# A change to a kernel

A Trainium2 kernel in raw Bass. Each change is traced through the code before it is run; then its result is given, and at the end why.

## The inputs

From the reference program:

~~~python
D_MODEL = 1024
BATCH = 1
SEQ = 512
DEPTH = 1
POOL_WIDTH = D_MODEL // 2
POOL_GROUPS = 4
POOL_GROUP_WIDTH = POOL_WIDTH // POOL_GROUPS
POOL_WINDOWS = (2, 4, 8, 16)
CONV_WIDTH = D_MODEL // 2
CONV_KERNEL = 31
N_BRANCHES = 2
IN_WIDTH = POOL_WIDTH + 2 * CONV_WIDTH + N_BRANCHES * D_MODEL
PEER_HEADS = 8
PEER_KEY_DIM = 256
PEER_HALF_DIM = PEER_KEY_DIM // 2
N_KEYS = 128
N_EXPERTS = N_KEYS * N_KEYS
PEER_TOPK_HALF = 16
PEER_TOPK = 16
PEER_CHUNK = 128
N_MOD = 6
EPS = 1e-6
HEAD_DIM = 64
N_DIFF_HEADS = (D_MODEL // 2) // (2 * HEAD_DIM)
N_DIL_HEADS = (D_MODEL // 2) // HEAD_DIM
DIFF_WIDTH = N_DIFF_HEADS * 2 * HEAD_DIM
DIL_WIDTH = N_DIL_HEADS * HEAD_DIM
MIX_WIDTH = DIFF_WIDTH + DIL_WIDTH
D_FF = 256 * ((8 * D_MODEL // 3 + 255) // 256)
DILATED_CONFIGS = ((128, 1), (512, 4), (2048, 16))
NUM_BUCKETS = 32
MAX_DISTANCE = 2048
N_BIAS_COLS = 2 * N_DIFF_HEADS + N_DIL_HEADS
Q_BLOCK = 128
_drawn_inputs = setup_inputs
def setup_inputs(seed=0):
    out = dict(first_inputs(seed))
    for name, value in second_inputs(seed + 1).items():
        if name != "x":
            out[name + "_2"] = value
    return out
def setup_inputs(seed=0):
    import zlib
    import numpy as np
    out = dict(_drawn_inputs(seed))
    spreads = {}
    factors = {'ada_b': 4.127,
     'norm1_g': 4.018,
     'b_in': 8.0,
     'pool_scale': 5.26,
     'dw_bias': 21.537,
     'conv_ln_g': 13.855,
     'conv_ln_b': 60.373,
     'norm2_g': 10.03,
     'lambda_q1_2': 2.762,
     'lambda_k2_2': 7.878,
     'ffn2_norm_2': 3.183}
    for name, (base, spread) in spreads.items():
        noise = np.random.default_rng([zlib.crc32(name.encode()), seed]).standard_normal(out[name].shape)
        drawn = base * np.exp(spread * noise) if base else spread * noise
        out[name] = __import__('jax').numpy.asarray(drawn.astype(out[name].dtype))
    for name, factor in factors.items():
        out[name] = (out[name] * factor).astype(out[name].dtype)
    return out
~~~

## The kernel

This version passes the check below. Parts that the changes do not touch are left out, as marked.

~~~python
import math
from contextlib import ExitStack
from itertools import cycle
import numpy as np
import concourse.bass as bass
from concourse import mybir
F32 = mybir.dt.float32
F32R = mybir.dt.float32r
U32 = mybir.dt.uint32
ALU = mybir.AluOpType
ACT = mybir.ActivationFunctionType
AX_X = mybir.AxisListType.X
P = 128
S = 512
D = 1024
KT = D // P
TT = S // P
POOL_WINDOWS = (2, 4, 8, 16)
PAD_POOL = 16
CONV_K = 31
PAD_CONV = CONV_K - 1
CW = 512
CT = CW // P
# ... lines 24 to 33 left out
DIFF_HEADS = 4
# ... lines 35 to 40 left out
SLAB = 8
RAW_SLOTS = 6
SPLIT_SLOTS = 3
GELU_SLOTS = 4
UP_PER_HEAD = 5
KEPT_BACK = 68
BIAS_HEAD = 2
BIAS_PARTS = 8
BLOCKS_PER_GROUP = 2
GROUPS_PER_TILE = SLAB // BLOCKS_PER_GROUP
# ... lines 51 to 56 stand in the diff
G_TILES = 4
G_SLOTS = 3
CHUNK = 32
# ... lines 60 to 70 left out
N_COLS = _n
class Lane:
    def __init__(self, engine):
        self.engine, self.seen = engine, {}
    def wait_ge(self, sem, value):
        if value > self.seen.get(sem.name, 0):
            self.seen[sem.name] = value
            self.engine.wait_ge(sem, value)
# ... lines 79 to 82 left out
def program(nc, t, ctx):
    def sb(name, shape, dt=F32, stack=ctx):
        return stack.enter_context(nc.sbuf_tensor(name, shape, dt))
    sm = {}
# ... lines 87 to 103 stand in the diff
               "mapped turn_mm turned value_mm o_out sub_sq sub_mm sub_var sub_root sub_inv sub_out o_hi o_lo o_lo_pool x_att x_out")
    banks = [ctx.enter_context(nc.psum_tensor(f"bank{i}", [P, S], F32)) for i in range(8)]
    ident = sb("ident", [P, P])
    ones = sb("ones", [P, P])
    iota128 = sb("iota128", [P, P])
    iota16 = sb("iota16", [P, TOPK])
    cols = sb("cols", [P, N_COLS])
    window_fix = sb("window_fix", [P, CT, PAD_POOL])
    mod = sb("mod", [P, 48])
    c_act = sb("c_act", [P, KT])
    gain1 = sb("gain1", [P, KT])
# ... lines 115 to 119 left out
    h_hi = sb("h_hi", [P, KT, S], F32R)
    h_lo = sb("h_lo", [P, KT, S], F32R)
    tmp = sb("tmp", [P, 4, S])
    spare = sb("spare", [P, 3 * S])
    sq = spare[:, 0:2 * S].rearrange("p (a s) -> p a s", a=2)
# ... lines 125 to 128 left out
    sq_sum = sb("sq_sum", [P, S])
    raw = sb("raw", [P, RAW_SLOTS, SLAB * P])
    w_hi = sb("w_hi", [P, SPLIT_SLOTS, SLAB * P], F32R)
    w_lo = sb("w_lo", [P, SPLIT_SLOTS, SLAB * P], F32R)
    mix = ExitStack()
# ... lines 134 to 149 stand in the diff
    rows = sb("rows", [P, ROWS, D], stack=peer)
    h_tok = sb("h_tok", [P, D], stack=peer)
    y_tok = sb("y_tok", [P, D], stack=peer)
# ... lines 153 to 189 left out
    bias = sb("bias", [P, 4, S], stack=att)
    mult = sb("mult", [P, S], stack=att)
# ... lines 192 to 200 left out
    def col(name, k, w=1):
        base, width = COLS[name]
        assert k + w <= width
        return cols[:, base + k:base + k + w]
    def modc(part, k, w=1):
        return mod[:, part * KT + k:part * KT + k + w]
    stream, slab_of = [], {}
    def plan(name, slabs, key=None):
        for n in slabs:
# ... lines 210 to 227 stand in the diff
        plan("expert_u", range(UP_PER_HEAD * h, UP_PER_HEAD * (h + 1)), "up")
    plan("expert_u", range(UP_PER_HEAD * HEADS, KEPT_BACK + 1), "up")
    tile_order = list(range(KEPT_BACK, EXPERT_TILES)) + list(range(KEPT_BACK))
# ... lines 231 to 241 left out
    raw_of = [i for i, s in enumerate(stream) if s[1]]
    n_slabs = len(raw_of)
    w_of = {i: k for k, i in enumerate(raw_of)}
    on_pool = set(range(slab_of["query", 1], slab_of["up", UP_PER_HEAD * HEADS + 2]))
    lo_event, raw_free, n_ada, n_lo = {}, {}, 0, {"w_lo_dve": 0, "w_lo_pool": 0}
    for i in range(len(stream)):
        if i in w_of:
# ... lines 249 to 260 stand in the diff
        return sm["blocks"], end_of[slab_of[f"ffn_down{f}", 0] - 1] + FT * (n + 1)
    b_out_done = 16 * 2 * BIAS_PARTS
    chunks = DENSE // CHUNK
    def chunks_out(lane):
        lane.wait_ge(sm["chunk_out0"], 16 * chunks // 2)
        lane.wait_ge(sm["chunk_out1"], 16 * chunks // 2)
    def tensor_program():
        te = nc.tensor
        pe = Lane(te)
        emptied = {}
        def claim(turn, key, n, sem, value):
            b = next(turn)
            if b in emptied:
                pe.wait_ge(*emptied[b])
            emptied[b] = (sem, value)
            banks_of[key, n] = banks[b]
            return banks[b]
        def three(out, a_hi, a_lo, b_hi, b_lo, start, stop):
            te.matmul(out, a_hi, b_hi, start=start, stop=False)
            te.matmul(out, a_hi, b_lo, start=False, stop=False)
            te.matmul(out, a_lo, b_hi, start=False, stop=stop).then_inc(sm["blocks"], 1)
        def project(k, bank, a_hi, a_lo, tiles, ready, first=0, tokens=S):
            pe.wait_ge(*lo_event[k])
            for j, kt in enumerate(tiles):
                pe.wait_ge(*ready(kt))
                cut = slice((first + j) * P, (first + j + 1) * P)
                three(bank[:, 0:tokens], w_hi[:, k % SPLIT_SLOTS, cut], w_lo[:, k % SPLIT_SLOTS, cut], a_hi[:, kt, 0:tokens],
                      a_lo[:, kt, 0:tokens], j == 0, j == len(tiles) - 1)
        def project_both(k, bank_a, bank_b, a_hi, a_lo, ready):
            for kt in range(KT):
                pe.wait_ge(*ready(kt))
                for kk, bank in ((k, bank_a), (k + 1, bank_b)):
                    pe.wait_ge(*lo_event[kk])
# ... lines 294 to 303 stand in the diff
        def norm_ones(n):
            bank = claim(turn, "norm", n, sm["norm_root"], n + 1)
            if n == 0:
                pe.wait_ge(sm["square_add"], KT - 1)
            else:
                pe.wait_ge(sm["square_last"], n)
# ... lines 310 to 353 stand in the diff
            project(slab_of["up", b], claim(turn, "up", b, sm["gelu"], b + 1), h_hi, h_lo, range(KT), h_ready(KT), tokens=DENSE)
        def head_scores(h):
            pe.wait_ge(sm["keys_in"], 16)
# ... lines 357 to 363 left out
        def last_tokens():
            pe.wait_ge(sm["h_tok"], 1)
            for half in range(2):
                bank = claim(main, "h_tok", half, sm["h_tok"], half + 2)
                for j in range(KT // 2):
                    kt = half * KT // 2 + j
# ... lines 370 to 372 left out
        project_both(slab_of["query", 0], claim(main, "query", 0, sm["q_out"], 1), claim(main, "query", 1, sm["q_out"], 2),
# ... lines 374 to 379 stand in the diff
                for n in (2 * h + 2, 2 * h + 3):
                    project(slab_of["query", n], claim(main, "query", n, sm["q_out"], n + 1), h_hi, h_lo, range(KT), h_ready(KT))
# ... lines 382 to 405 left out
        for _ in range(KT):
            next(rest_of_up)
        for n, src in enumerate((sel_s, sel_i[:, 0], sel_i[:, 1])):
# ... lines 409 to 422 left out
        for _ in rest_of_up:
# ... lines 424 to 439 left out
        turn = cycle(range(8))
# ... lines 441 to 473 left out
        for half in range(2):
# ... lines 475 to 552 left out
        turn = cycle(range(8))
# ... lines 554 to 562 left out
    def scalar_program():
        se = nc.scalar
        ac = Lane(se)
        next_hi = [0]
        def ahead(u):
            while next_hi[0] < min(u + SPLIT_SLOTS, n_slabs):
                k = next_hi[0]
                next_hi[0] += 1
                i = raw_of[k]
                ac.wait_ge(sm[f"raw_in{i % RAW_SLOTS}"], 16 * (i // RAW_SLOTS + 1))
                if k >= SPLIT_SLOTS:
                    ac.wait_ge(sm["blocks"], end_of[k - SPLIT_SLOTS])
                se.copy(w_hi[:, k % SPLIT_SLOTS, :], raw[:, i % RAW_SLOTS, :]).then_inc(sm["w_hi"], 1)
        def square(n, k, scale=1.0):
# ... lines 577 to 582 left out
        def ring(n, k):
# ... lines 584 to 586 left out
            else:
                before = KT - 1 + (n - 1) * (KT - 2)
                if k > 2:
                    ac.wait_ge(sm["square_add"], before + k - 2)
                else:
                    ac.wait_ge(sm["square_add"], before)
                    ac.wait_ge(sm["square_last"], n - 1)
        def norm_root(n, out, bias=eps):
# ... lines 595 to 621 stand in the diff
                ac.wait_ge(sm["glu"], c)
            ac.wait_ge(*done_slab("in", 4 + 2 * c))
            se.activation(a_val[:], banks_of["a", c][:], ACT.Identity, bias=col("b_in", CT + c)).then_inc(sm["a_out"], 1)
# ... lines 625 to 634 stand in the diff
                ac.wait_ge(sm["square_add"], KT - 1)
# ... lines 636 to 656 stand in the diff
            ahead(slab_of["out", n])
            ac.wait_ge(sm["x_mix"], n + 1)
# ... lines 659 to 686 left out
        for half in range(2):
# ... lines 688 to 772 left out
            ac.wait_ge(sm["blocks"], end_of[slab_of["down", tile_order[-1]]] - 2 * (DT - tt) + 1)
# ... lines 774 to 811 left out
        for half in range(2):
# ... lines 813 to 894 left out
    def vector_program():
        ve = nc.vector
# ... lines 897 to 918 stand in the diff
                    k = w_of[i]
# ... lines 920 to 931 stand in the diff
            v.wait_ge(sm["norm_root"], n + 1)
            ve.reciprocal(out[:], out[:]).then_inc(sm["norm_inv"], 1)
        def last_square(n):
# ... lines 935 to 942 stand in the diff
                        v.wait_ge(sm["h_lo_pool"], len([i for i in range(k - 3) if i % 3 == 2]))
                ve.scalar_tensor_tensor(tmp[:, k % 4, :], x[:, k, :], gain(k), rstd[:], ALU.mult, ALU.mult).then_inc(sm["scaled"], 1)
            rest_of = lambda k: len([i for i in range(k + 1) if not (pool_part and i % 3 == 2)])
            scale(0)
            for k in range(KT):
                if k + 1 < KT:
                    scale(k + 1)
                if pool_part and k % 3 == 2:
                    continue
                v.wait_ge(sm["h_hi"], h_hi_before[j] + k + 1)
                if shift is None:
                    ve.tensor_tensor(h_lo[:, k, :], tmp[:, k % 4, :], h_hi[:, k, :].bitcast(F32), ALU.subtract).then_inc(sm["h_lo"], 1)
                else:
                    ve.scalar_tensor_tensor(h_lo[:, k, :], tmp[:, k % 4, :], shift(k), h_hi[:, k, :].bitcast(F32), ALU.add,
                                            ALU.subtract).then_inc(sm["h_lo"], 1)
# ... lines 958 to 976 stand in the diff
                    for c in pair:
                        tap, src, acc = col("dw_kernel", c * CONV_K + j), glu[:, c, j:j + S], conv[:, c, :]
                        if j == 0:
                            v.wait_ge(sm["glu"], c + 1)
                            v.wait_ge(sm["pads"], 3)
                            ve.tensor_scalar(acc, src, tap, col("dw_bias", c), ALU.mult, ALU.add).then_inc(sm[f"tap{c}"], 1)
                        else:
# ... lines 984 to 1033 stand in the diff
            if c:
                ln_rest(c - 1)
        ln_rest(CT - 1)
        def merged_rest(n):
# ... lines 1038 to 1070 stand in the diff
        def best_sixteen(scores, values, places, n):
            base = n_route[0]
# ... lines 1073 to 1087 left out
        for h in range(HEADS):
# ... lines 1089 to 1121 left out
            for half in range(2):
                v.wait_ge(sm["route"], base + 6 + half)
                ve.tensor_reduce(sel_i[:, half, :, h, :], hits[half], AX_X, ALU.add).then_inc(sm["route"], 1)
            v.wait_ge(sm["route"], base + 9)
# ... lines 1126 to 1131 stand in the diff
        e_ = cand[:].rearrange("p t a b -> p (t a b)")[:, 0:TT * HEADS * TOPK].rearrange("p (g k) -> p g k", k=TOPK)
        v.wait_ge(sm["route"], n_route[0])
        ve.tensor_tensor(e_, values, best, ALU.subtract).then_inc(sm["soft_e"], 1)
# ... lines 1135 to 1139 left out
        ve.tensor_tensor(values, e_, soft[:].unsqueeze(2).to_broadcast([P, TT * HEADS, TOPK]), ALU.mult).then_inc(sm["gated"], 1)
# ... lines 1141 to 1206 left out
        for tt in range(DT):
# ... lines 1208 to 1214 stand in the diff
        for dt in range(KT):
            v.wait_ge(sm["y_turn"], dt + 1)
            ve.scalar_tensor_tensor(x[:, dt, :], banks_of["y_turn", dt][:], modc(5, dt), x[:, dt, :], ALU.mult, ALU.add).then_inc(sm["x_peer"], 1)
# ... lines 1218 to 1349 left out
            ve.tensor_tensor(x[:, n, :], banks_of["out2", n][:], x[:, n, :], ALU.add).then_inc(sm["x_att"], 1)
# ... lines 1351 to 1357 left out
    def pool_program():
        ge = nc.gpsimd
        po = Lane(ge)
        next_lo = [k for k in range(n_slabs) if k in on_pool]
        def ahead(u):
            while next_lo and next_lo[0] < u + SPLIT_SLOTS:
                k = next_lo.pop(0)
                po.wait_ge(sm["w_hi"], k + 1)
# ... lines 1366 to 1405 stand in the diff
            kind, h, j = row_order[e]
            n = h * TOPK + j
            po.wait_ge(sm["route"], ROUTE_OPS * (h + 1))
# ... lines 1409 to 1412 left out
        def bias_rows(part):
            kind, q = divmod(part, BIAS_PARTS)
# ... lines 1415 to 1464 left out
    def sync_program():
        sp = Lane(nc.sync)
        def load(i):
            if i >= RAW_SLOTS:
                sp.wait_ge(*raw_free[i - RAW_SLOTS])
            nc.sync.dma_start(raw[:, i % RAW_SLOTS, :], stream[i][0]).then_inc(sm[f"raw_in{i % RAW_SLOTS}"], 16)
        def load_g(n):
            if n >= G_SLOTS:
                sp.wait_ge(sm["weighed"], G_TILES * (n - G_SLOTS + 1))
# ... lines 1474 to 1479 stand in the diff
            key = stream[i][1]
            if i == raw_of[slab_of["query", 2 * BIAS_HEAD]]:
                sp.wait_ge(sm["norm_sum"], 2)
                nc.sync.dma_start(table, t["rel_bias"]).then_inc(sm["table_in"], 16)
# ... lines 1484 to 1544 left out
    banks_of = {}
# ... lines 1546 to 1558 left out
def slabs(w):
    k, n = w.shape
    b = w.reshape(k // P, P, n // P, P).transpose(2, 0, 1, 3).reshape(-1, SLAB, P, P)
    return np.ascontiguousarray(b.transpose(0, 2, 1, 3).reshape(-1, P, SLAB * P))
# ... lines 1563 to 1582 left out
    for kind in range(2):
# ... lines 1584 to 1595 left out
def laid_out(a):
    o = dict(constants())
    o["x"] = np.ascontiguousarray(a["x"][0].T.reshape(KT, P, S).transpose(1, 0, 2))
    vectors = {n: columns(a[n].reshape(-1)) for n in COLS if n != "dw_kernel"}
# ... lines 1600 to 1611 stand in the diff
    u = a["expert_u"][0].reshape(EXPERT_TILES, P, KT, P)
    o["expert_u"] = np.ascontiguousarray(u.transpose(0, 3, 2, 1).reshape(EXPERT_TILES, P, KT * P))
# ... lines 1614 to 1645 left out
~~~

## The check

Each version is built for the chip and then run in the instruction-level simulator with its race detector on. The run must end, and the outputs must be finite and agree with the reference within bounds. A version can fail by a data race, a semaphore race, a deadlock, NaN or inf, wrong values, a read of memory that it has not written, or a refusal by the build. The simulator fills memory that was never written with NaN and refuses most reads of bytes that still belong to an earlier tile.

## Change 1, to the kernel above

~~~diff
--- before.py
+++ after.py
@@ -51,6 +51,10 @@
 ACT_SLOTS = 4
 ROWS = 6
 UNITS_AHEAD = 4
+IN_ORDER = list(range(4, 12)) + list(range(4)) + list(range(12, 28))
+POOL_AT = 4
+SUM_AT = 14
+ADA_AFTER_OUT = 2
 QK_PAIRS = [(c, 4 + c) for c in range(4)] + [(8 + c, 12 + c) for c in range(4)]
 COPY_LAG = 4
 HOT_SLOTS = 3
@@ -87,17 +91,17 @@
     def semaphores(names):
         for name in names.split():
             sm[name] = ctx.enter_context(nc.semaphore(name))
-    semaphores("cols_in const_in x_in pool_w_in keys_in table_in att_in bias_out chunk_out0 chunk_out1 g_in0 g_in1 g_in2 out_done")
+    semaphores("cols_in const_in x_in0 x_in1 pool_w_in keys_in table_in att_in bias_out chunk_out0 chunk_out1 g_in0 g_in1 g_in2 out_done")
     semaphores(" ".join(f"gelu_kept{i}" for i in range(GELU_SLOTS)))
     semaphores(" ".join(f"gelu_in{i}" for i in range(GELU_SLOTS)))
     semaphores(" ".join(f"row_in{i}" for i in range(ROWS)))
     semaphores(" ".join(f"raw_in{i}" for i in range(RAW_SLOTS)))
     semaphores("bias_in0 bias_in1 bias_in2 bias_in3")
     semaphores("w_hi w_lo_dve w_lo_pool blocks")
-    semaphores("c_sig c_act ada_step ada_sum mod gains")
+    semaphores("c_sig c_act ada_col mod_col ada_step ada_sum mod gains")
     semaphores("square square_add square_last norm_sum norm_root norm_inv scaled h_hi h_lo h_lo_pool both_g")
     semaphores("pads p_out window mixed a_out sig_out glu tap0 tap1 tap2 tap3 conv_sum centered conv_sq conv_sqsum conv_root "
-               "conv_inv pool_mm pool_scaled b_hi b_lo ln_y ln_sig ln_out gates merge_p merge_c merge_add m_hi m_lo x_mix")
+               "conv_inv pool_mm pool_scaled p_hi p_lo c_hi c_lo ln_y ln_sig ln_out gates merge_p merge_c merge_add m_hi m_lo x_mix")
     semaphores("q_out h_mm h_tok scores route soft_e soft gated sel_mm sel_t gate_tok hot_dve hot_mm staged")
     semaphores("gelu weighed act_hi act_lo row_used dot_gelu dot_weight y_zero y_act y_dve y_turn bias_mm bias_row x_peer gain_f")
     semaphores("ffn_g ffn_silu ffn_u ffn_m f_hi f_lo x_ffn x_norm v_out qk_out lam lam_exp score_mm biased neg_max prob "
@@ -134,16 +138,20 @@
     ada_acc = sb("ada_acc", [P, 2, D], stack=mix)
     gates = sb("gates", [P, 2 * KT, S], stack=mix)
     conv = sb("conv", [P, CT, S], stack=mix)
-    mixed = sb("mixed", [P, CT, S], stack=mix)
     pool_w = sb("pool_w", [P, CT, P], stack=mix)
+    pooling = ExitStack()
+    mixed = sb("mixed", [P, CT, S], stack=pooling)
+    pooling.close()
+    p_hi = sb("p_hi", [P, CT, S], F32R, stack=mix)
+    p_lo = sb("p_lo", [P, CT, S], F32R, stack=mix)
     front = ExitStack()
     p_pad = sb("p_pad", [P, CT, PAD_POOL + S], stack=front)
     a_val = sb("a_val", [P, S], stack=front)
     glu = sb("glu", [P, CT, PAD_CONV + S], stack=front)
     pooled = sb("pooled", [P, 2, PAD_POOL + S], stack=front)
     front.close()
-    b_hi = sb("b_hi", [P, KT, S], F32R, stack=mix)
-    b_lo = sb("b_lo", [P, KT, S], F32R, stack=mix)
+    c_hi = sb("c_hi", [P, CT, S], F32R, stack=mix)
+    c_lo = sb("c_lo", [P, CT, S], F32R, stack=mix)
     mix.close()
     peer = ExitStack()
     gelu = sb("gelu", [P, GELU_SLOTS, DENSE], stack=peer)
@@ -210,18 +218,23 @@
             if key:
                 slab_of[key, n] = sum(1 for s in stream if s[1])
             stream.append((t[name][n], key))
-    plan("ada_w", range(16))
-    ada_rest = list(range(16, 48))
-    for n in range(28):
-        plan("w_in", [n], "in")
-        if n % 4:
-            plan("ada_w", [ada_rest.pop(0)])
-    for n in range(8):
-        plan("w_merge", [n], "merge")
-        plan("ada_w", [ada_rest.pop(0)])
-    plan("ada_w", ada_rest)
-    plan("w_out", range(8), "out")
+    ada_cols = {}
+    def plan_cols(tiles):
+        for n in range(2 * tiles[0], 2 * tiles[-1] + 2):
+            ada_cols[len(stream)] = n
+            stream.append((t["ada_cols"][n], None))
+    plan_cols(range(3))
+    plan("w_in", IN_ORDER[:3], "in")
+    plan_cols(range(3, KT))
+    plan("ada_w", range(KT))
+    plan("w_in", IN_ORDER[3:], "in")
+    plan("w_pool_up", range(4), "merge_p")
+    plan("w_conv_out", range(4), "merge_c")
+    for n in range(KT):
+        plan("w_out", [n], "out")
+        plan("ada_w", range(KT + ADA_AFTER_OUT * n, KT + ADA_AFTER_OUT * (n + 1)))
     plan("w_query", [0, 1], "query")
+    plan("ada_w", range(3 * KT, 4 * KT))
     for h in range(HEADS):
         if h + 1 < HEADS:
             plan("w_query", [2 * h + 2, 2 * h + 3], "query")
@@ -249,12 +262,15 @@
             name = "w_lo_pool" if w_of[i] in on_pool else "w_lo_dve"
             n_lo[name] += 1
             lo_event[w_of[i]] = raw_free[i] = (sm[name], n_lo[name])
+        elif i in ada_cols:
+            raw_free[i] = (sm["ada_col"], ada_cols[i] + 1)
         else:
             n_ada += 1
             raw_free[i] = (sm["ada_step"], n_ada)
-    by_turns = [slab_of[key, n] for key, n in (("in", 0), ("in", 2), ("query", 0), ("gate_up0", 0), ("out2", 0), ("gate_up1", 0))]
+    by_turns = [slab_of[key, n] for key, n in (("query", 0), ("gate_up0", 0), ("out2", 0), ("gate_up1", 0))]
     blocks_of = [2 * DT if stream[i][1] == "down" else SLAB for i in raw_of]
     end_of = [sum(blocks_of[:k + 1 + (k in by_turns)]) - (k in by_turns) for k in range(n_slabs)]
+    end_of[0:3] = [3 * SLAB - 2, 3 * SLAB - 1, 3 * SLAB]
     def done_slab(key, n):
         return sm["blocks"], end_of[slab_of[key, n]]
     def done_down(f, n):
@@ -294,10 +310,20 @@
                     cut = slice(kt * P, (kt + 1) * P)
                     three(bank[:], w_hi[:, kk % SPLIT_SLOTS, cut], w_lo[:, kk % SPLIT_SLOTS, cut], a_hi[:, kt, :], a_lo[:, kt, :],
                           kt == 0, kt == KT - 1)
+        def ada_columns(j):
+            if j == 0:
+                banks_of["mod", 0] = claim(turn, "mod", 0, sm["mod_col"], 2 * KT)
+                pe.wait_ge(sm["c_act"], 1)
+            for n in (2 * j, 2 * j + 1):
+                i = [i for i in ada_cols if ada_cols[i] == n][0]
+                pe.wait_ge(sm[f"raw_in{i % RAW_SLOTS}"], 16 * (i // RAW_SLOTS + 1))
+                for kt in range(KT):
+                    a = te.matmul(banks_of["mod", 0][:, n:n + 1], raw[:, i % RAW_SLOTS, kt * P:(kt + 1) * P], c_act[:, kt:kt + 1],
+                                  start=kt == 0, stop=kt == KT - 1)
+                a.then_inc(sm["ada_col"], 1)
         def ada_sum(part):
-            bank = claim(turn, "ada", part, sm["mod"], part + 1)
-            pe.wait_ge(sm["const_in"], 80)
-            pe.wait_ge(sm["ada_step"], KT * (part + 1))
+            bank = claim(turn, "ada", part, sm["mod"], part - 1)
+            pe.wait_ge(sm["ada_step"], KT * (part - 1))
             for n in range(KT):
                 a = te.matmul(bank[:, n:n + 1], ada_acc[:, part % 2, n * P:(n + 1) * P], ones[:, 0:1], start=True, stop=True)
             a.then_inc(sm["ada_sum"], 1)
@@ -310,44 +336,64 @@
             te.matmul(bank[:], ones[:], sq_sum[:], start=True, stop=True).then_inc(sm["norm_sum"], 1)
         turn = cycle(range(8))
         h_ready = lambda base: lambda kt: (sm["h_lo"], base + kt + 1)
-        ada_sum(0)
+        ada_columns(0)
+        ada_columns(1)
+        ada_columns(2)
+        pe.wait_ge(sm["const_in"], 80)
         norm_ones(0)
-        ada_sum(1)
-        for c in (0, 2):
-            project_both(slab_of["in", c], claim(turn, "p", c, sm["p_out"], c + 1), claim(turn, "p", c + 1, sm["p_out"], c + 2),
-                         h_hi, h_lo, h_ready(0))
+        ada_columns(3)
+        ada_columns(4)
+        three_banks = [claim(turn, "a", 0, sm["a_out"], 1), claim(turn, "sig", 0, sm["sig_out"], 1), claim(turn, "a", 1, sm["a_out"], 2)]
+        for kt in range(KT):
+            if kt + 5 < KT:
+                ada_columns(kt + 5)
+            pe.wait_ge(sm["h_lo"], kt + 1)
+            for k, bank in enumerate(three_banks):
+                pe.wait_ge(*lo_event[k])
+                cut = slice(kt * P, (kt + 1) * P)
+                three(bank[:], w_hi[:, k, cut], w_lo[:, k, cut], h_hi[:, kt, :], h_lo[:, kt, :], kt == 0, kt == KT - 1)
+        for c in range(1, CT):
+            if c > 1:
+                project(slab_of["in", 4 + 2 * c], claim(turn, "a", c, sm["a_out"], c + 1), h_hi, h_lo, range(KT), h_ready(0))
+            project(slab_of["in", 5 + 2 * c], claim(turn, "sig", c, sm["sig_out"], c + 1), h_hi, h_lo, range(KT), h_ready(0))
+        ada_sum(2)
         for c in range(CT):
-            project(slab_of["in", 4 + 2 * c], claim(turn, "a", c, sm["a_out"], c + 1), h_hi, h_lo, range(KT), h_ready(0))
-            project(slab_of["in", 5 + 2 * c], claim(turn, "sig", c, sm["sig_out"], c + 1), h_hi, h_lo, range(KT), h_ready(0))
+            project(slab_of["in", c], claim(turn, "p", c, sm["p_out"], c + 1), h_hi, h_lo, range(KT), h_ready(0))
+        def conv_sums(cs):
+            for c in cs:
+                pe.wait_ge(sm[f"tap{c}"], CONV_K)
+                a = te.matmul(sum_bank[:], ones[:], conv[:, c, :], start=c == 0, stop=c == CT - 1)
+            return a
         for n in range(2 * KT):
-            if n == 2:
-                ada_sum(2)
-            if n == 13:
-                ada_sum(3)
+            if n == POOL_AT:
+                pe.wait_ge(sm["pool_w_in"], 16)
+                for c in range(CT):
+                    bank = claim(turn, "pool", c, sm["pool_scaled"], c + 1)
+                    pe.wait_ge(sm["mixed"], c + 1)
+                    te.matmul(bank[:], pool_w[:, c, :], mixed[:, c, :], start=True, stop=True).then_inc(sm["pool_mm"], 1)
             project(slab_of["in", 12 + n], claim(turn, "gate", n, sm["gates"], n + 1), h_hi, h_lo, range(KT), h_ready(0))
-        bank = claim(turn, "conv_sum", 0, sm["centered"], CT)
-        for c in range(CT):
-            pe.wait_ge(sm[f"tap{c}"], CONV_K)
-            a = te.matmul(bank[:], ones[:], conv[:, c, :], start=c == 0, stop=c == CT - 1)
-        a.then_inc(sm["conv_sum"], 1)
-        pe.wait_ge(sm["pool_w_in"], 16)
-        for c in range(CT):
-            bank = claim(turn, "pool", c, sm["pool_scaled"], c + 1)
-            pe.wait_ge(sm["mixed"], c + 1)
-            te.matmul(bank[:], pool_w[:, c, :], mixed[:, c, :], start=True, stop=True).then_inc(sm["pool_mm"], 1)
+        def merge(kind, n, a_hi, a_lo, ready):
+            project(slab_of[kind, n // 2], claim(turn, kind, n, sm[kind], n + 1), a_hi, a_lo, range(CT), ready, n % 2 * CT)
+        sum_bank = claim(turn, "conv_sum", 0, sm["centered"], CT)
+        conv_sums((0, 1))
+        for n in range(4):
+            merge("merge_p", n, p_hi, p_lo, lambda kt: (sm["p_lo"], kt + 1))
+        conv_sums((2, 3)).then_inc(sm["conv_sum"], 1)
+        for n in (4, 5):
+            merge("merge_p", n, p_hi, p_lo, lambda kt: (sm["p_lo"], kt + 1))
         bank = claim(turn, "conv_sq", 0, sm["conv_root"], 1)
         for c in range(CT):
             pe.wait_ge(sm["conv_sq"], c + 1)
             te.matmul(bank[:], ones[:], sq[:, c % 2, :], start=c == 0, stop=c == CT - 1).then_inc(sm["conv_sqsum"], 1)
+        for n in (6, 7):
+            merge("merge_p", n, p_hi, p_lo, lambda kt: (sm["p_lo"], kt + 1))
+        for n in range(KT):
+            merge("merge_c", n, c_hi, c_lo, lambda kt: (sm["c_lo"], kt + 1))
         for n in range(KT):
             if n == 6:
-                ada_sum(4)
-            k = slab_of["merge", n]
-            project(k, claim(turn, "merge_p", n, sm["merge_p"], n + 1), b_hi, b_lo, range(CT), lambda kt: (sm["b_lo"], kt + 1))
-            project(k, claim(turn, "merge_c", n, sm["merge_c"], n + 1), b_hi, b_lo, range(CT, KT), lambda kt: (sm["b_lo"], kt + 1), CT)
-        ada_sum(5)
-        for n in range(KT):
+                ada_sum(3)
             project(slab_of["out", n], claim(turn, "out", n, sm["x_mix"], n + 1), h_hi, h_lo, range(KT), lambda kt: (sm["m_lo"], kt + 1))
+        ada_sum(4)
         norm_ones(1)
         main, side = cycle(range(4)), cycle(range(4, 8))
         def up(b, turn):
@@ -374,6 +420,8 @@
                      h_hi, h_lo, h_ready(KT))
         last_tokens()
         head_scores(0)
+        turn = main
+        ada_sum(5)
         b = 0
         for h in range(HEADS):
             if h + 1 < HEADS:
@@ -595,27 +643,34 @@
             se.preload_act_table(ACT.Sqrt)
             ac.wait_ge(sm["norm_sum"], n + 1)
             se.activation(out[:], banks_of["norm", n][:], ACT.Sqrt, scale=1.0 / D, bias=bias[:, 0:1]).then_inc(sm["norm_root"], 1)
-        se.dma_start(cols[:], t["cols"]).then_inc(sm["cols_in"], 16)
+        for n in range(2):
+            se.dma_start(x[:, 4 * n:4 * n + 4, :], t["x"][:, 4 * n:4 * n + 4, :]).then_inc(sm[f"x_in{n}"], 16)
         for dst, name in ((ones, "ones"), (ident, "ident"), (window_fix, "window_fix"), (iota128, "iota128"), (iota16, "iota16")):
             se.dma_start(dst[:], t[name]).then_inc(sm["const_in"], 16)
         ac.wait_ge(sm["cols_in"], 16)
         se.activation(c_act[:], col("c", 0, 8), ACT.Sigmoid).then_inc(sm["c_sig"], 1)
-        se.dma_start(x[:], t["x"]).then_inc(sm["x_in"], 16)
-        ac.wait_ge(sm["x_in"], 16)
         for k in range(KT):
+            if k % 4 == 0:
+                ac.wait_ge(sm[f"x_in{k // 4}"], 16)
             square(0, k)
+        def mod_columns(j):
+            ac.wait_ge(sm["ada_col"], 2 * j + 2)
+            for n, part in ((2 * j, 1), (2 * j + 1, 0)):
+                se.activation(modc(part, j), banks_of["mod", 0][:, n:n + 1], ACT.Identity, bias=col("ada_b", part * KT + j)).then_inc(
+                    sm["mod_col"], 1)
+        mod_columns(0)
+        mod_columns(1)
         ac.wait_ge(sm["pads"], 1)
         norm_root(0, rstd)
         ahead(0)
-        ac.wait_ge(sm["mod"], 2)
+        mod_columns(2)
         for k in range(KT):
+            if k + 3 < KT:
+                mod_columns(k + 3)
             ac.wait_ge(sm["scaled"], k + 1)
+            ac.wait_ge(sm["mod_col"], 2 * k + 2)
             se.activation(h_hi[:, k, :], tmp[:, k % 4, :], ACT.Identity, bias=modc(0, k)).then_inc(sm["h_hi"], 1)
         se.dma_start(pool_w[:], t["pool_w"]).then_inc(sm["pool_w_in"], 16)
-        for c in range(CT):
-            ahead(slab_of["in", c])
-            ac.wait_ge(*done_slab("in", c))
-            se.activation(p_pad[:, c, PAD_POOL:], banks_of["p", c][:], ACT.Identity, bias=col("b_in", c)).then_inc(sm["p_out"], 1)
         for c in range(CT):
             ahead(slab_of["in", 4 + 2 * c])
             if c:
@@ -625,10 +680,20 @@
             ahead(slab_of["in", 5 + 2 * c])
             ac.wait_ge(*done_slab("in", 5 + 2 * c))
             se.activation(tmp[:, c % 2, :], banks_of["sig", c][:], ACT.Sigmoid, bias=col("b_in", 2 * CT + c)).then_inc(sm["sig_out"], 1)
+        for c in range(CT):
+            ahead(slab_of["in", c])
+            ac.wait_ge(*done_slab("in", c))
+            se.activation(p_pad[:, c, PAD_POOL:], banks_of["p", c][:], ACT.Identity, bias=col("b_in", c)).then_inc(sm["p_out"], 1)
         for n in range(2 * KT):
             ahead(slab_of["in", 12 + n])
+            if n == POOL_AT + 1:
+                for c in range(CT):
+                    ac.wait_ge(sm["pool_scaled"], c + 1)
+                    se.copy(p_hi[:, c, :], tmp[:, c, :]).then_inc(sm["p_hi"], 1)
             ac.wait_ge(*done_slab("in", 12 + n))
             se.activation(gates[:, n, :], banks_of["gate", n][:], ACT.Sigmoid, bias=col("b_in", 3 * CT + n)).then_inc(sm["gates"], 1)
+        for m in range(4):
+            ahead(slab_of["merge_p", m])
         for c in range(CT):
             ac.wait_ge(sm["centered"], c + 1)
             if c == 0:
@@ -636,21 +701,18 @@
             if c >= 2:
                 ac.wait_ge(sm["conv_sqsum"], c - 1)
             se.activation(sq[:, c % 2, :], conv[:, c, :], ACT.Square).then_inc(sm["conv_sq"], 1)
-        for c in range(CT):
-            ac.wait_ge(sm["pool_scaled"], c + 1)
-            se.copy(b_hi[:, c, :], tmp[:, c, :]).then_inc(sm["b_hi"], 1)
         se.preload_act_table(ACT.Sqrt)
         ac.wait_ge(sm["conv_sqsum"], CT)
         se.activation(rstd[:], banks_of["conv_sq", 0][:], ACT.Sqrt, scale=1.0 / CW, bias=eps[:]).then_inc(sm["conv_root"], 1)
         for c in range(CT):
             ac.wait_ge(sm["ln_y"], c + 1)
-            ac.wait_ge(sm["b_lo"], c + 1)
+            ac.wait_ge(sm["p_lo"], c + 1)
             se.activation(tmp[:, c, :], conv[:, c, :], ACT.Sigmoid, bias=col("conv_ln_b", c)).then_inc(sm["ln_sig"], 1)
         for c in range(CT):
             ac.wait_ge(sm["ln_out"], c + 1)
-            se.copy(b_hi[:, CT + c, :], tmp[:, c, :]).then_inc(sm["b_hi"], 1)
+            se.copy(c_hi[:, c, :], tmp[:, c, :]).then_inc(sm["c_hi"], 1)
         for n in range(KT):
-            ahead(slab_of["merge", n])
+            ahead(slab_of["merge_c", n // 2])
             ac.wait_ge(sm["merge_add"], n + 1)
             se.copy(h_hi[:, n, :], tmp[:, n % 2 * 2, :]).then_inc(sm["m_hi"], 1)
         for n in range(KT):
@@ -897,22 +959,24 @@
         v = Lane(ve)
         next_raw, n_ada_done = [0], [0]
         def ada_step(i):
-            part, k = divmod(n_ada_done[0], KT)
+            part, k = 2 + n_ada_done[0] // KT, n_ada_done[0] % KT
             n_ada_done[0] += 1
             w, acc, c = raw[:, i % RAW_SLOTS, :], ada_acc[:, part % 2, :], c_act[:, k:k + 1]
             v.wait_ge(sm[f"raw_in{i % RAW_SLOTS}"], 16 * (i // RAW_SLOTS + 1))
             v.wait_ge(sm["c_act"], 1)
             if k == 0:
-                if part > 1:
-                    v.wait_ge(sm["ada_sum"], part - 1)
+                if part > 3:
+                    v.wait_ge(sm["ada_sum"], part - 3)
                 ve.tensor_scalar(acc, w, c, None, ALU.mult).then_inc(sm["ada_step"], 1)
             else:
-                v.wait_ge(sm["ada_step"], KT * part + k)
+                v.wait_ge(sm["ada_step"], KT * (part - 2) + k)
                 ve.scalar_tensor_tensor(acc, w, c, acc, ALU.mult, ALU.add).then_inc(sm["ada_step"], 1)
         def ahead(u):
-            while next_raw[0] < len(stream) and (next_raw[0] not in w_of or w_of[next_raw[0]] < u + SPLIT_SLOTS):
+            while next_raw[0] <= raw_of[min(u + SPLIT_SLOTS, n_slabs) - 1]:
                 i = next_raw[0]
                 next_raw[0] += 1
+                if i in ada_cols:
+                    continue
                 if i not in w_of:
                     ada_step(i)
                 elif w_of[i] not in on_pool:
@@ -920,12 +984,8 @@
                     v.wait_ge(sm["w_hi"], k + 1)
                     ve.tensor_tensor(w_lo[:, k % SPLIT_SLOTS, :], raw[:, i % RAW_SLOTS, :], w_hi[:, k % SPLIT_SLOTS, :].bitcast(F32),
                                      ALU.subtract).then_inc(sm["w_lo_dve"], 1)
-        def ada_only(n):
-            while n_ada_done[0] < n:
-                ada_step(next_raw[0])
-                next_raw[0] += 1
         def modulate(part):
-            v.wait_ge(sm["ada_sum"], part + 1)
+            v.wait_ge(sm["ada_sum"], part - 1)
             ve.tensor_tensor(mod[:, part * KT:(part + 1) * KT], banks_of["ada", part][:, 0:KT], col("ada_b", part * KT, KT),
                              ALU.add).then_inc(sm["mod"], 1)
         def invert(n, out):
@@ -935,8 +995,10 @@
             v.wait_ge(sm["square"], KT * (n + 1))
             v.wait_ge(sm["square_add"], KT - 1 + (KT - 2) * n)
             ve.tensor_tensor(sq_sum[:], sq_sum[:], sq[:, (KT - 1) % 2, :], ALU.add).then_inc(sm["square_last"], 1)
-        def normed(j, gain, shift, pool_part):
+        def normed(j, gain, shift, pool_part, first=None):
             def scale(k):
+                if first:
+                    first(k)
                 if k >= 4:
                     v.wait_ge(sm["h_lo"], h_lo_before[j] + rest_of(k - 4))
                     if pool_part:
@@ -958,19 +1020,18 @@
         v.wait_ge(sm["cols_in"], 16)
         v.wait_ge(sm["c_sig"], 1)
         ve.tensor_tensor(c_act[:], c_act[:], col("c", 0, 8), ALU.mult).then_inc(sm["c_act"], 1)
-        ada_only(8)
-        modulate(0)
-        ada_only(14)
+        for k in range(1, KT):
+            v.wait_ge(sm["square"], k + 1)
+            v.wait_ge(sm["square_add"], k - 1)
+            ve.tensor_tensor(sq_sum[:], sq_sum[:], sq[:, k % 2, :], ALU.add).then_inc(sm["square_add"], 1)
         invert(0, rstd)
-        ada_only(16)
-        modulate(1)
         ahead(0)
-        v.wait_ge(sm["mod"], 2)
-        ve.scalar_tensor_tensor(gain1[:], modc(1, 0, KT), 1.0, col("norm1_g", 0, KT), ALU.add, ALU.mult).then_inc(sm["gains"], 1)
-        v.wait_ge(sm["gains"], 1)
         v.wait_ge(sm["norm_inv"], 1)
-        v.wait_ge(sm["x_in"], 16)
-        normed(0, lambda k: gain1[:, k:k + 1], lambda k: modc(0, k), False)
+        def column_gain(k):
+            v.wait_ge(sm["mod_col"], 2 * k + 1)
+            ve.scalar_tensor_tensor(gain1[:, k:k + 1], modc(1, k), 1.0, col("norm1_g", k), ALU.add, ALU.mult).then_inc(sm["gains"], 1)
+            v.wait_ge(sm["gains"], k + 1)
+        normed(0, lambda k: gain1[:, k:k + 1], lambda k: modc(0, k), False, column_gain)
         def taps():
             for pair in ((0, 1), (2, 3)):
                 for j in range(CONV_K):
@@ -984,50 +1045,89 @@
                             v.wait_ge(sm[f"tap{c}"], j)
                             ve.scalar_tensor_tensor(acc, src, tap, acc, ALU.mult, ALU.add).then_inc(sm[f"tap{c}"], 1)
                     yield
+        n_window = [0]
+        def window_mean(c):
+            v.wait_ge(sm["pads"], 2)
+            v.wait_ge(sm["p_out"], c + 1)
+            if c:
+                v.wait_ge(sm["mixed"], c)
+            w, src, shift, lv, lo_col = POOL_WINDOWS[c], p_pad[:, c, :], 1, 0, 0
+            while shift < w:
+                lo_col += shift
+                dst = pooled[:, lv % 2, :]
+                v.wait_ge(sm["window"], n_window[0])
+                ve.tensor_tensor(dst[:, lo_col:], src[:, lo_col:], src[:, lo_col - shift:PAD_POOL + S - shift], ALU.add).then_inc(sm["window"], 1)
+                n_window[0] += 1
+                src, shift, lv = dst, shift * 2, lv + 1
+            v.wait_ge(sm["const_in"], 80)
+            v.wait_ge(sm["window"], n_window[0])
+            ve.tensor_tensor(src[:, PAD_POOL:2 * PAD_POOL], src[:, PAD_POOL:2 * PAD_POOL], window_fix[:, c, :], ALU.mult).then_inc(sm["window"], 1)
+            n_window[0] += 1
+            v.wait_ge(sm["window"], n_window[0])
+            ve.scalar_tensor_tensor(mixed[:, c, :], src[:, PAD_POOL:], 1.0 / w, p_pad[:, c, PAD_POOL:], ALU.mult, ALU.subtract).then_inc(
+                sm["mixed"], 1)
         tap_work = taps()
-        for c in range(CT):
-            ahead(slab_of["in", c])
+        def some_taps(n):
+            for _ in range(n):
+                next(tap_work, None)
         for c in range(CT):
             for half in range(2):
                 ahead(slab_of["in", 4 + 2 * c + half])
+                if c == 1 and half == 1:
+                    modulate(2)
                 if half:
                     v.wait_ge(sm["sig_out"], c + 1)
                     ve.tensor_tensor(glu[:, c, PAD_CONV:], a_val[:], tmp[:, c % 2, :], ALU.mult).then_inc(sm["glu"], 1)
                 if c > 1:
-                    for _ in range(3):
-                        next(tap_work, None)
+                    some_taps(3)
+        for c in range(CT):
+            ahead(slab_of["in", c])
+            if c:
+                window_mean(c - 1)
+            some_taps(2)
+        def pool_rest(c):
+            v.wait_ge(sm["p_hi"], c + 1)
+            ve.tensor_tensor(p_lo[:, c, :], tmp[:, c, :], p_hi[:, c, :].bitcast(F32), ALU.subtract).then_inc(sm["p_lo"], 1)
         for n in range(2 * KT):
             ahead(slab_of["in", 12 + n])
-            if n == 3:
-                modulate(2)
-            if n == 14:
-                modulate(3)
-            for _ in range(3):
-                next(tap_work, None)
+            if n == 0:
+                window_mean(CT - 1)
+            some_taps(3)
+            if n == POOL_AT + 1:
+                for c in range(CT):
+                    v.wait_ge(sm["pool_mm"], c + 1)
+                    ve.tensor_scalar(tmp[:, c, :], banks_of["pool", c][:], col("pool_scale", c), None, ALU.mult).then_inc(sm["pool_scaled"], 1)
+                    if c:
+                        pool_rest(c - 1)
+                pool_rest(CT - 1)
+        for m in range(4):
+            ahead(slab_of["merge_p", m])
         for _ in tap_work:
             pass
+        def gated(n):
+            if n == 0:
+                v.wait_ge(sm["gates"], 2 * KT)
+            v.wait_ge(sm["blocks"], end_of[slab_of["merge_p", n // 2]] - CT * (1 - n % 2))
+            ve.tensor_tensor(gates[:, n, :], banks_of["merge_p", n][:], gates[:, n, :], ALU.mult).then_inc(sm["merge_p"], 1)
+        gated(0)
+        gated(1)
         v.wait_ge(sm["conv_sum"], 1)
         for c in range(CT):
             ve.scalar_tensor_tensor(conv[:, c, :], banks_of["conv_sum", 0][:], -1.0 / CW, conv[:, c, :], ALU.mult, ALU.add).then_inc(
                 sm["centered"], 1)
-        def pool_rest(c):
-            v.wait_ge(sm["b_hi"], c + 1)
-            ve.tensor_tensor(b_lo[:, c, :], tmp[:, c, :], b_hi[:, c, :].bitcast(F32), ALU.subtract).then_inc(sm["b_lo"], 1)
-        for c in range(CT):
-            v.wait_ge(sm["pool_mm"], c + 1)
-            ve.tensor_scalar(tmp[:, c, :], banks_of["pool", c][:], col("pool_scale", c), None, ALU.mult).then_inc(sm["pool_scaled"], 1)
-            if c:
-                pool_rest(c - 1)
-        pool_rest(CT - 1)
+        for n in range(2, 6):
+            gated(n)
         v.wait_ge(sm["conv_root"], 1)
         ve.reciprocal(rstd[:], rstd[:]).then_inc(sm["conv_inv"], 1)
         v.wait_ge(sm["conv_inv"], 1)
         for c in range(CT):
             v.wait_ge(sm["conv_sq"], c + 1)
             ve.scalar_tensor_tensor(conv[:, c, :], conv[:, c, :], col("conv_ln_g", c), rstd[:], ALU.mult, ALU.mult).then_inc(sm["ln_y"], 1)
+        gated(6)
+        gated(7)
         def ln_rest(c):
-            v.wait_ge(sm["b_hi"], CT + c + 1)
-            ve.tensor_tensor(b_lo[:, CT + c, :], tmp[:, c, :], b_hi[:, CT + c, :].bitcast(F32), ALU.subtract).then_inc(sm["b_lo"], 1)
+            v.wait_ge(sm["c_hi"], c + 1)
+            ve.tensor_tensor(c_lo[:, c, :], tmp[:, c, :], c_hi[:, c, :].bitcast(F32), ALU.subtract).then_inc(sm["c_lo"], 1)
         for c in range(CT):
             v.wait_ge(sm["ln_sig"], c + 1)
             ve.scalar_tensor_tensor(tmp[:, c, :], conv[:, c, :], col("conv_ln_b", c), tmp[:, c, :], ALU.add, ALU.mult).then_inc(sm["ln_out"], 1)
@@ -1038,33 +1138,33 @@
             v.wait_ge(sm["m_hi"], n + 1)
             ve.tensor_tensor(h_lo[:, n, :], tmp[:, n % 2 * 2, :], h_hi[:, n, :].bitcast(F32), ALU.subtract).then_inc(sm["m_lo"], 1)
         for n in range(KT):
-            ahead(slab_of["merge", n])
-            v.wait_ge(sm["blocks"], end_of[slab_of["merge", n]] - CT)
-            v.wait_ge(sm["gates"], 2 * KT)
+            ahead(slab_of["merge_c", n // 2])
+            v.wait_ge(sm["blocks"], end_of[slab_of["merge_c", n // 2]] - CT * (1 - n % 2))
             if n >= 2:
                 v.wait_ge(sm["m_lo"], n - 1)
-            ve.tensor_tensor(tmp[:, n % 2 * 2, :], banks_of["merge_p", n][:], gates[:, n, :], ALU.mult).then_inc(sm["merge_p"], 1)
-            v.wait_ge(*done_slab("merge", n))
-            if n >= 2:
-                v.wait_ge(sm["merge_add"], n - 1)
-            ve.tensor_tensor(tmp[:, n % 2 * 2 + 1, :], banks_of["merge_c", n][:], gates[:, KT + n, :], ALU.mult).then_inc(sm["merge_c"], 1)
+            else:
+                v.wait_ge(sm["c_lo"], CT)
+            i = n % 2 * 2
+            ve.tensor_tensor(tmp[:, i, :], banks_of["merge_c", n][:], gates[:, KT + n, :], ALU.mult).then_inc(sm["merge_c"], 1)
+            v.wait_ge(sm["merge_c"], n + 1)
+            ve.tensor_tensor(tmp[:, i, :], tmp[:, i, :], gates[:, n, :], ALU.add).then_inc(sm["merge_add"], 1)
             if n:
                 merged_rest(n - 1)
-            if n == 7:
-                modulate(4)
         merged_rest(KT - 1)
         for n in range(KT):
             ahead(slab_of["out", n])
             if n == 0:
-                modulate(5)
-                v.wait_ge(sm["mod"], 3)
+                v.wait_ge(sm["mod"], 1)
+            if n == 6:
+                modulate(3)
             v.wait_ge(*done_slab("out", n))
             ve.scalar_tensor_tensor(x[:, n, :], banks_of["out", n][:], modc(2, n), x[:, n, :], ALU.mult, ALU.add).then_inc(sm["x_mix"], 1)
+        modulate(4)
         last_square(1)
-        v.wait_ge(sm["mod"], 5)
+        v.wait_ge(sm["mod"], 3)
         ve.scalar_tensor_tensor(gain2[:], modc(4, 0, KT), 1.0, col("norm2_g", 0, KT), ALU.add, ALU.mult).then_inc(sm["gains"], 1)
         invert(1, rstd)
-        v.wait_ge(sm["gains"], 2)
+        v.wait_ge(sm["gains"], KT + 1)
         v.wait_ge(sm["norm_inv"], 2)
         normed(1, lambda k: gain2[:, k:k + 1], lambda k: modc(3, k), False)
         n_route = [0]
@@ -1126,6 +1226,8 @@
             ve.scalar_tensor_tensor(row_idx[:, h * TOPK:(h + 1) * TOPK], sel_i[:, 0, DT, h, :], float(P), sel_i[:, 1, DT, h, :], ALU.mult,
                                     ALU.add).then_inc(sm["route"], 1)
             n_route[0] += 10
+            if h == 0:
+                modulate(5)
         assert n_route[0] == ROUTE_OPS * HEADS
         values = sel_s[:].rearrange("p t h k -> p (t h) k")
         best = sel_s[:, :, :, 0:1].rearrange("p t h k -> p (t h) k").to_broadcast([P, TT * HEADS, TOPK])
@@ -1208,7 +1310,7 @@
             v.wait_ge(sm["blocks"], end_of[slab_of["down", tile_order[-1]]] - 2 * (DT - tt) + 2)
             ve.tensor_copy(y_all[:, tt, S:D], banks_of["y", 2 * tt + 1][:]).then_inc(sm["y_dve"], 1)
         v.wait_ge(sm["gain_f"], 1)
-        v.wait_ge(sm["mod"], 6)
+        v.wait_ge(sm["mod"], 4)
         def scaled_rest(j, dt, gain):
             v.wait_ge(sm["h_hi"], h_hi_before[j] + dt + 1)
             ve.scalar_tensor_tensor(h_lo[:, dt, :], x[:, dt, :], gain, h_hi[:, dt, :].bitcast(F32), ALU.mult, ALU.subtract).then_inc(sm["h_lo"], 1)
@@ -1366,40 +1468,14 @@
                 ge.tensor_tensor(w_lo[:, k % SPLIT_SLOTS, :], raw[:, raw_of[k] % RAW_SLOTS, :], w_hi[:, k % SPLIT_SLOTS, :].bitcast(F32),
                                  ALU.subtract).then_inc(sm["w_lo_pool"], 1)
         def add_squares(n):
-            before = 0 if n == 0 else KT - 1 + (KT - 2) * (n - 1)
-            for k in range(1, KT if n == 0 else KT - 1):
+            before = KT - 1 + (KT - 2) * (n - 1)
+            for k in range(1, KT - 1):
                 po.wait_ge(sm["square"], KT * n + k + 1)
                 po.wait_ge(sm["square_add"], before + k - 1)
                 ge.tensor_tensor(sq_sum[:], sq_sum[:], sq[:, k % 2, :], ALU.add).then_inc(sm["square_add"], 1)
         ge.memset(eps[:], EPS).then_inc(sm["pads"], 1)
-        add_squares(0)
         ge.memset(p_pad[:, :, 0:PAD_POOL], 0.0).then_inc(sm["pads"], 1)
         ge.memset(glu[:, :, 0:PAD_CONV], 0.0).then_inc(sm["pads"], 1)
-        n_window = 0
-        po.wait_ge(sm["pads"], 2)
-        for c, w in enumerate(POOL_WINDOWS):
-            po.wait_ge(sm["p_out"], c + 1)
-            src, shift, lv, lo_col = p_pad[:, c, :], 1, 0, 0
-            while shift < w:
-                lo_col += shift
-                dst = pooled[:, lv % 2, :]
-                po.wait_ge(sm["window"], n_window)
-                ge.tensor_tensor(dst[:, lo_col:], src[:, lo_col:], src[:, lo_col - shift:PAD_POOL + S - shift], ALU.add).then_inc(sm["window"], 1)
-                n_window += 1
-                src, shift, lv = dst, shift * 2, lv + 1
-            body = mixed[:, c, :]
-            po.wait_ge(sm["window"], n_window)
-            ge.tensor_scalar(body, src[:, PAD_POOL:], 1.0 / w, None, ALU.mult).then_inc(sm["window"], 1)
-            po.wait_ge(sm["const_in"], 80)
-            po.wait_ge(sm["window"], n_window + 1)
-            ge.tensor_tensor(body[:, 0:PAD_POOL], body[:, 0:PAD_POOL], window_fix[:, c, :], ALU.mult).then_inc(sm["window"], 1)
-            n_window += 2
-            po.wait_ge(sm["window"], n_window)
-            ge.tensor_tensor(body, body, p_pad[:, c, PAD_POOL:], ALU.subtract).then_inc(sm["mixed"], 1)
-        for n in range(KT):
-            po.wait_ge(sm["merge_p"], n + 1)
-            po.wait_ge(sm["merge_c"], n + 1)
-            ge.tensor_tensor(tmp[:, n % 2 * 2, :], tmp[:, n % 2 * 2, :], tmp[:, n % 2 * 2 + 1, :], ALU.add).then_inc(sm["merge_add"], 1)
         add_squares(1)
         rows_expert = {"u": t["expert_u_rows"], "v": t["expert_v"].rearrange("b p d -> (b p) d")}
         def gather(e):
@@ -1474,6 +1550,7 @@
             b0 = tile_order[n * G_TILES]
             nc.sync.dma_start(g_tile[:, n % G_SLOTS].rearrange("p c b t -> p c (b t)"),
                               g_dram[:, :, b0:b0 + G_TILES, :].rearrange("c p b t -> p c (b t)")).then_inc(sm[f"g_in{n % G_SLOTS}"], 16)
+        nc.sync.dma_start(cols[:], t["cols"]).then_inc(sm["cols_in"], 16)
         first_down = raw_of[slab_of["down", tile_order[0]]]
         for i in range(len(stream)):
             load(i)
@@ -1600,12 +1677,15 @@
     vectors["dw_kernel"] = a["dw_kernel"][0].T.reshape(CT, P, CONV_K).transpose(1, 0, 2).reshape(P, -1)
     o["cols"] = np.ascontiguousarray(np.concatenate([vectors[n] for n in COLS], axis=1))
     ada = a["ada_w"][0].reshape(KT, P, 6, D)
-    o["ada_w"] = np.ascontiguousarray(ada.transpose(2, 0, 1, 3).reshape(6 * KT, P, D))
+    o["ada_w"] = np.ascontiguousarray(ada.transpose(2, 0, 1, 3)[2:].reshape(4 * KT, P, D))
+    by_tile = ada[:, :, 1::-1].reshape(KT, P, 2, KT, P)
+    o["ada_cols"] = np.ascontiguousarray(by_tile.transpose(3, 2, 1, 0, 4).reshape(2 * KT, P, D))
     w = a["w_in"][0]
     value_gate = [w[:, CW + half * CW + c * P:CW + half * CW + (c + 1) * P] for c in range(CT) for half in range(2)]
     o["w_in"] = slabs(np.concatenate([w[:, :CW]] + value_gate + [w[:, 3 * CW:]], axis=1))
     o["pool_w"] = np.ascontiguousarray(a["pool_w"][0].transpose(1, 0, 2))
-    o["w_merge"] = slabs(np.concatenate([a["pool_up"][0], a["conv_out"][0]], axis=0))
+    o["w_pool_up"] = slabs(a["pool_up"][0])
+    o["w_conv_out"] = slabs(a["conv_out"][0])
     o["w_out"] = slabs(a["w_out"][0])
     o["w_query"] = slabs(a["w_query"][0])
     o["keys"] = np.ascontiguousarray(np.stack([a["sub_keys_1"][0].T, a["sub_keys_2"][0].T], axis=1))
~~~

### Trace

1. Hunks in order.
 - Constants: `IN_ORDER`, `POOL_AT`, `SUM_AT`, `ADA_AFTER_OUT`.
 - Semaphores: `x_in0/1`, `ada_col`, `mod_col`, `p_hi/p_lo`, `c_hi/c_lo`.
 - SBUF: `mixed` under a stack closed at once, `p_hi/p_lo` after it, `c_hi/c_lo` over `front`.
 - Stream: column tiles of `ada_cols`, reordered `w_in`, split merge weights, late `ada_w`.
 - Event tables: `raw_free`, `by_turns`, `end_of[0:3]`.
 - TensorE: `ada_columns`, a three-slab start, `ada_sum(2)` after the value/gate projections, pool and merge order.
 - ScalarE: `x` in two loads, `mod_columns`, later `p_out`, new `p_hi/c_hi` copies.
 - VectorE: parts 2 to 5 only, squares, `window_mean`, `modulate(2)` at `c == 1 and half == 1`, `gated`, merge adds.
 - GpSimd loses squares, windows and merge adds. Sync loads `cols`. Host arrays follow.

2. Slab numbers. `IN_ORDER` begins 4,5,...,11, so `slab_of["in",4]`=0, 5→1, 6→2, 7→3, 8→4, 9→5, 10→6, 11→7, and `("in",0)`→8. The three-slab loop does 24 blocks; at kt=7 slabs 0, 1, 2 finish at 22, 23, 24. `end_of[0:3] = [22, 23, 24]` agrees.

3. `mixed` and `p_hi` share 8192 bytes. Could `p_hi[c]` overwrite `mixed[c]` before its matmul? ScalarE waits `pool_scaled >= c+1`; VectorE incremented that after `pool_mm >= c+1`, the matmul that read `mixed[c]`. Closed. `c_hi/c_lo` cover 16384 bytes of `p_pad`, `a_val` and part of `glu`; they are written after `ln_out`, which follows `conv_sum`, itself after `tap3` reached 31. Closed too.

4. Merge weights. `slabs` on a 512 x 1024 array gives 4 slabs of two output tiles by four contraction tiles. `first = n % 2 * CT` cuts 0..3 or 4..7, and `gated` waits `end_of - CT*(1 - n%2)`, so n=0 waits end-4 and n=1 the end. These agree. Does `merge_add` read `gates[n]` without a wait on `merge_p`? By claims, `merge_p` 0..7 take banks 4,5,6,7,0,1,3,4 and `merge_c` 0..7 take 5,6,7,0,1,2,3,4. `merge_c 0` waits `merge_p >= 2`, `merge_c 4` waits 6, `merge_c 7` waits 8; the blocks VectorE then waits for carry that ordering. Closed.

5. Taps. There are 62 yields. The calls give 4 x 3 + 4 x 2 + 16 x 3 = 68, so all taps run before VectorE calls `ahead(slab_of["merge_p", m])`. TensorE's `conv_sums((2, 3))` therefore does not block behind that call.

6. `square_add` now comes from VectorE for the first norm and from GpSimd for the second. Could increments mix? VectorE makes 7; GpSimd's first add waits `square_add >= 7`. Ordered.

7. `mod` bank: TensorE writes column n+1.. while ScalarE reads columns 2j, 2j+1 after `ada_col >= 2j+2`. The bytes are disjoint but the bank and quadrants are one. The Trainium skill's page "PSUM — Partial Sum Buffer" says two engines in one bank and quadrant at once collide even at disjoint columns. ScalarE's `mod_columns(0)` is ordered after column 1 only, and TensorE's `ada_columns(1)` has no wait on `mod_col`. An overlap is possible; whether it occurs depends on timing.

8. `modulate(2)` on VectorE. The lines are `if c == 1 and half == 1: modulate(2)`, and inside `v.wait_ge(sm["ada_sum"], part - 1)`, that is `ada_sum >= 1`. Which instruction supplies it? `ada_sum` is incremented only by `a.then_inc(sm["ada_sum"], 1)` in TensorE's `ada_sum(part)`, and its first call is now `ada_sum(2)`. It stands after the loop `for c in range(1, CT)`, at the loop's own indentation. TensorE must therefore first finish sig1 (slab 3), a2 (4), sig2 (5), a3 (6) and sig3 (7).

9. Can TensorE get through slabs 6 and 7? `project` opens with `pe.wait_ge(*lo_event[k])`. `on_pool` begins at `slab_of["query", 1]`, so slabs 6 and 7 have `lo_event` on `w_lo_dve`: VectorE must write them. VectorE's trips:
 - before the loop, `ahead(0)` goes to `raw_of[2]`, slabs 0..2;
 - c=0, half 0: `ahead(0)`, nothing new; half 1: `ahead(1)`, slab 3;
 - c=1, half 0: `ahead(2)`, slab 4; half 1: `ahead(3)`, slab 5, then `modulate(2)`.
 Slab 6 is written only by `ahead(4)`, at c=2, half 0, after `modulate(2)`. The eight part-2 `ada_step` items precede slab 3 in the stream, so `ada_step >= 8` is not the obstacle; the weights are.

10. Does any path break this cycle? VectorE waits at `ada_sum >= 1`. Its queue is strict FIFO by the Trainium skill's TensorE page, so no later subtraction passes. TensorE can do slabs 3, 4 and 5 at most, then waits at `lo_event[6]` for a3, with `ada_sum(2)` behind two projections. The same page allows only LDWEIGHTS to be pulled ahead; matmuls stay in program order. ScalarE also stalls: at c=2 it waits `glu >= 2` before writing `a_val`, and `glu` for c=1 stands after `modulate(2)` on VectorE. GpSimd makes no `w_lo` before query slab 1. The cycle depends on no timing.

11. Remaining place: part 5 of `ada_w` follows query slab 1 in the stream. The last printed VectorE `ahead` before the heads, at out 7, reaches only query 1. Whether a later call consumes these eight tiles before `modulate(5)` stands in omitted lines, so nothing is concluded.

12. Weighing. The bank overlap of step 7 depends on timing and on bank-level detection. The cycle of steps 8 to 10 holds on every schedule: VectorE needs `ada_sum(2)`, which stands behind weights VectorE has yet to split. The forecast is that the run stops early in the projections with VectorE, TensorE and ScalarE all waiting.

Verdict before the run: it deadlocks (chance of passing: 3 in 100).

### Result

The version failed with a data race.

~~~text
PsumBankConflict: PSUM bank conflict (core 0): Activation READ(bank0) and the earlier PE WRITE(bank0) both use PSUM bank 0, partitions 0-31, and nothing orders them: the earlier instruction is PE instruction #25 and engine Activation is only synchronized with PE instructions through #16.
Prior Instruction I-78 :  PE Matmult wait:S[raw_in3]>=16 out=[dt.float32@bank0_set+3:[[512, 128], [1, 1]]] in=[dt.float32@c_act_set:[[8, 128], [1, 1]], dt.float32@raw_set+3072:[[6144, 128], [1, 128]]] start_tensor_calc=True stop_tensor_calc=False tile_size=(128, 128) tile_position=(0, 0) 
Current Instruction I-13251 : ACT Activation wait:S[ada_col]>=2 out=[dt.float32@mod_set+8:[[48, 128], [1, 1]]] in=[dt.float32@bank0_set:[[512, 128], [1, 1]], dt.float32@cols_set+16:[[281, 128], [1, 1]], 1, 0] func=ActivationFunctionType.Identity  update:S[mod_col]++1
~~~

## Trying a fix

Step 7 found this fault: the Activation reading bank 0 after `ada_col` >= 2 is in `mod_columns(0)`, while PE instruction #25, waiting on `raw_in3`, writes column 3 in `ada_columns(1)`. A repair must keep reads and writes off one bank: alternate banks 0 and 7, with a `mod_col` wait before reuse. Steps 8 to 10 suggest a later `modulate(2)`; step 11 a certain consumer.

~~~diff
--- before.py
+++ after.py
@@ -313,11 +313,13 @@
         def ada_columns(j):
             if j == 0:
-                banks_of["mod", 0] = claim(turn, "mod", 0, sm["mod_col"], 2 * KT)
+                claim(turn, "mod", 0, sm["mod_col"], 2 * KT)
+                banks_of["mod", 1], emptied[7] = banks[7], (sm["mod_col"], 2 * KT)
                 pe.wait_ge(sm["c_act"], 1)
+            pe.wait_ge(sm["mod_col"], 2 * j - 2)
             for n in (2 * j, 2 * j + 1):
                 i = [i for i in ada_cols if ada_cols[i] == n][0]
                 pe.wait_ge(sm[f"raw_in{i % RAW_SLOTS}"], 16 * (i // RAW_SLOTS + 1))
                 for kt in range(KT):
-                    a = te.matmul(banks_of["mod", 0][:, n:n + 1], raw[:, i % RAW_SLOTS, kt * P:(kt + 1) * P], c_act[:, kt:kt + 1],
+                    a = te.matmul(banks_of["mod", j % 2][:, n:n + 1], raw[:, i % RAW_SLOTS, kt * P:(kt + 1) * P], c_act[:, kt:kt + 1],
                                   start=kt == 0, stop=kt == KT - 1)
                 a.then_inc(sm["ada_col"], 1)
@@ -657,5 +659,5 @@
             ac.wait_ge(sm["ada_col"], 2 * j + 2)
             for n, part in ((2 * j, 1), (2 * j + 1, 0)):
-                se.activation(modc(part, j), banks_of["mod", 0][:, n:n + 1], ACT.Identity, bias=col("ada_b", part * KT + j)).then_inc(
+                se.activation(modc(part, j), banks_of["mod", j % 2][:, n:n + 1], ACT.Identity, bias=col("ada_b", part * KT + j)).then_inc(
                     sm["mod_col"], 1)
         mod_columns(0)
@@ -1074,6 +1076,4 @@
             for half in range(2):
                 ahead(slab_of["in", 4 + 2 * c + half])
-                if c == 1 and half == 1:
-                    modulate(2)
                 if half:
                     v.wait_ge(sm["sig_out"], c + 1)
@@ -1085,4 +1085,6 @@
             if c:
                 window_mean(c - 1)
+            else:
+                modulate(2)
             some_taps(2)
         def pool_rest(c):
@@ -1168,4 +1170,5 @@
         v.wait_ge(sm["norm_inv"], 2)
         normed(1, lambda k: gain2[:, k:k + 1], lambda k: modc(3, k), False)
+        ahead(slab_of["query", 0])
         n_route = [0]
         def best_sixteen(scores, values, places, n):
~~~

Pair j writes its bank only after the reads of pair j - 2, and bank 7 reaches `sig` 2 after `mod_col` 16, so no claim shifts. ScalarE supplies each awaited count before it needs the blocked pair. `modulate(2)` now follows the splits of slabs 6 and 7. The added `ahead` consumes part 5 and does nothing if that is already done. Left-out lines in the heads and the reused SBUF remain the main risk. Chance of passing: 77 in 100.

The patched version passed the check.

The run confirms that the patched version meets the bounds without a race or deadlock; it was not run on a chip. The two banks and the wait on `mod_col` together cure the fault: pair 1 now writes bank 7, away from the read of bank 0, and from pair 2 on TensorE waits for the drain of pair j - 2. The try's "must keep reads and writes off one bank" is too strict: accesses to the same bank are safe when a wait orders them, as the reuse of each bank here shows. The move of `modulate(2)` was not tested alone, nor was the added `ahead`, a guess at left-out lines. The first try's "step 11 a certain consumer" overstates: "nothing is concluded" there.

## Why change 1 failed

The deciding rule is in the Trainium skill's page "PSUM — Partial Sum Buffer": accesses by two engines to one bank and quadrant that overlap in time raise `PSUM_COLLISION`, and colliding reads mostly return wrong data. Before the change, `ada_sum` counted once, after a part's last matmul, and each part had its own claim, so VectorE read a finished bank. Whether the two accesses overlap on a chip was not run.

The trace in hindsight. Step 7 found the pair, then left it at "An overlap is possible; whether it occurs depends on timing." Step 12 repeated this and added a doubt about "bank-level detection". The check has a race detector, and it asks whether the accesses are ordered. Step 7 had already established that `ada_columns(1)` has no wait on `mod_col`, so no overlap in time had to be shown.

Step 12 also left out position. `ada_columns(0)` to `ada_columns(2)` open TensorE's work, and `mod_columns(0)` precedes ScalarE's `ahead(0)`. The cycle starts only at VectorE's `c == 1 and half == 1`, so the race is met first.

The cycle of steps 8 to 10 survives a recount: `ahead(3)` stops at slab 5, while `ada_sum(2)` needs slabs 6 and 7. The race masked it, and no run showed it. The patched version does not have it: `modulate(2)` now comes at `c == 0` of the later loop, after an `ahead` that reaches slab 10.

To carry over. When two engines access one PSUM bank in the same quadrant, check that every such pair of accesses is ordered, whatever columns are used: either the drain waits for the write, or the write waits for the drain. Then compare where each fault stands in the program before ranking an unordered pair below a later deadlock.
